# A change to a kernel

A Trainium2 kernel in raw Bass. Each change is traced through the code before it is run; then its result is given, and at the end why.

## The inputs

From the reference program:

~~~python
D_MODEL = 1024
BATCH = 1
SEQ = 256
DEPTH = 1
HEAD_DIM = 64
MIX_WIDTH = D_MODEL
A_WIDTH = D_MODEL // 4
A_HEADS = A_WIDTH // HEAD_DIM
A_DK = HEAD_DIM
A_DV = HEAD_DIM
B_WIDTH = D_MODEL // 2
B_BLOCKS = B_WIDTH // HEAD_DIM
B_CONV = 4
LRU_C = 8.0
C_WIDTH = MIX_WIDTH - A_WIDTH - B_WIDTH
C_HEADS = C_WIDTH // HEAD_DIM
C_DV = HEAD_DIM
C_DK = C_DV // 2
C_GATE_RANK = 16
C_GATE_NORM = 16.0
CHUNK = 64
D_FF = 2688
FFN_CONV = 3
EPS = 1e-6
F_FLOOR = 1e-20
IN_SIZES = (A_HEADS * A_DK, A_HEADS * A_DK, A_HEADS * A_DV, A_HEADS * A_DV,
            B_WIDTH, B_WIDTH,
            C_HEADS * C_DK, C_HEADS * C_DK, C_WIDTH, C_WIDTH, C_GATE_RANK)
IN_SPLITS = tuple(int(s) for s in np.cumsum(IN_SIZES)[:-1])
IN_COLS = int(sum(IN_SIZES))
DEPTH_2 = 2
BLK = 128
GRID_W = 64
WIN_HEADS = 4
WIN_KV_HEADS = 2
WINDOW = 128
MLA_HEADS = 4
MLA_Q_RANK = 256
MLA_KV_RANK = 128
MLA_NOPE = 64
MLA_ROPE = 32
MLA_V = 64
AX_HEADS = 4
AX_KV_HEADS = 2
DIFF_HEADS = 4
DIFF_QK = 32
def setup_inputs(seed=0):
    out = dict(first_inputs(seed))
    for name, value in second_inputs(seed + 1).items():
        if name != "x":
            out[name + "_2"] = value
    return out
def setup_inputs(seed=0):
    import zlib
    import numpy as np
    out = dict(_drawn_inputs(seed))
    spreads = {}
    factors = {'hgrn_norm': 3.765,
     'rg_b_a': 8.0,
     'rg_b_x': 4.866,
     'gla_b_gate': 4.128,
     'gla_norm': 3.719,
     'win_sink_2': 8.0,
     'mla_q_norm_2': 8.0,
     'mla_kv_norm_2': 8.0,
     'ax_q_norm_2': 8.0,
     'ax_k_norm_2': 8.0,
     'diff_subln_2': 8.0}
    for name, (base, spread) in spreads.items():
        noise = np.random.default_rng([zlib.crc32(name.encode()), seed]).standard_normal(out[name].shape)
        drawn = base * np.exp(spread * noise) if base else spread * noise
        out[name] = jnp.asarray(drawn.astype(out[name].dtype))
    for name, factor in factors.items():
        out[name] = (out[name] * factor).astype(out[name].dtype)
    return out
~~~

## The kernel

This version passes the check below. Parts that the changes do not touch are left out, as marked.

~~~python
from contextlib import ExitStack
import numpy as np
import concourse.bass as bass
from concourse import mybir
from concourse.alu_op_type import AluOpType as ALU
F32 = mybir.dt.float32
BF16 = mybir.dt.bfloat16
I32 = mybir.dt.int32
F32R = mybir.dt.float32r
ACT = mybir.ActivationFunctionType
X = mybir.AxisListType.X
P = 128
S = 256
M = S // P
# ... lines 15 to 51 left out
def groups_of(f):
    body = FFN_TILES[f] - TAIL
    first = 2 + body % 2
    starts = [0] + list(range(first, body, 2))
# ... lines 56 to 107 left out
class Signal:
    def __init__(self, sem):
        self.sem, self.n, self.at, self.counted = sem, 0, {}, False
    def one(self, event=None, by=1):
        self.n += by
        self.at[event] = self.n
        return by
    def dma(self, event=None):
        return self.one(event, 16)
    def __getitem__(self, event):
        return self.at[event] if self.counted else 1
class Rehearsal:
    def __getattr__(self, name):
        return lambda *args, **kw: self
def program(nc, A, C, out):
    ctx = ExitStack()
    with ctx:
        def sb(name, shape, dt=F32):
            return ctx.enter_context(nc.sbuf_tensor(name, shape, dt))
        bank = [ctx.enter_context(nc.psum_tensor(f"bank{i}", [P, HALF], F32)) for i in range(8)]
        signals = []
        def signal(name):
# ... lines 130 to 136 stand in the diff
        norm_rows_loaded, gains_loaded = signal("norm_rows_loaded"), signal("layer_gains_loaded")
        up_weights_loaded, stored = signal("mla_weights_loaded"), signal("output_stored")
        wt_loaded = [signal(f"weights_loaded{i}") for i in range(2)]
        dn_loaded = [signal(f"down_loaded{i}") for i in range(2)]
        wt_high, wt_low_v, wt_low_p = signal("weights_high"), signal("weights_low_vector"), signal("weights_low_pool")
        dn_high, dn_low = signal("down_high"), signal("down_low")
        t_done, tok_done = signal("feature_product_done"), signal("token_product_done")
        gate_done, up_done, down_done, sum_done = (signal(n) for n in ("gate_done", "up_done", "down_done", "ffn_sum_done"))
        conv_a, conv_v, nonlin_done, prod_done, prod_high, prod_low = (signal(n) for n in (
            "conv_begun", "conv_tap_done", "nonlin_done", "product_done", "product_high", "product_low"))
        tok_gate_up, act_turned = signal("token_gate_up_done"), signal("act_transposed")
        x_added, var_done, dev_done, scale_done = (signal(n) for n in ("x_added", "variance_done", "deviation_done", "scale_done"))
        normed_a, normed_v = signal("normed_scalar"), signal("normed_vector")
        h_turned = signal("h_transposed")
        h_high, h_low = signal("h_high"), signal("h_low")
        cleared_p, first_cols_turned, first_cols_ok = signal("cleared"), signal("mix_gain_transposed"), signal("mix_gain_copied")
        cols_turned, cols_ok = signal("columns_transposed"), signal("columns_copied")
        t_copied_v, t_copied_a = signal("features_copied_vector"), signal("features_copied_scalar")
        tok_copied_a = signal("tokens_copied_scalar")
        softplus_ok, lb_exp, lb_ok, lb_diff = signal("softplus_done"), signal("bound_exp"), signal("bound_done"), signal("bound_diff")
        forget_sig, key_sig, forget_in = signal("forget_sigmoid"), signal("key_sigmoid"), signal("forget_scaled")
# ... lines 158 to 203 left out
        par1 = sb("par1", [P, 60])
# ... lines 205 to 263 left out
        def col(name, i=0, count=1):
            return par1[:, PAR_AT[name] + i:PAR_AT[name] + i + count]
# ... lines 266 to 325 left out
        def cols_source(c):
            kind, st, j = CHUNKS[c]
            w, c0 = {"t": (A["w_in"][0], (T_ORDER * 2)[j]), "tok": (A["w_in"][0], TOK_ORDER[j % 4]),
                     "out": (A["w_out"][0], j * WCOLS), "in2": (A["w_in_2"][st], STARTS2[j]),
                     "out2": (A["w_out_2"][st], j * WCOLS)}[kind]
            return w[:, c0:c0 + width_of(c)].rearrange("(k p) n -> p k n", p=P)
        def pair_source(c, w):
            _, f, j = CHUNKS[c]
            if f == 0:
                m = (A["ffn_w_gate"], A["ffn_w_val"])[w][0][:, j * P:(j + 1) * P]
            else:
                m = A["ffn_w_gu_2"][(f - 1) // 2, (f - 1) % 2][:, w * DFF2 + j * P:w * DFF2 + (j + 1) * P]
            return m.rearrange("(k p) n -> p k n", p=P)
        def down_source(g):
            f = max(i for i in range(len(FFN_FIRST)) if FFN_FIRST[i] <= g)
            m = A["ffn_w_down"][0] if f == 0 else A["ffn_w_down_2"][(f - 1) // 2, (f - 1) % 2]
# ... lines 342 to 395 left out
        def sync_program(sp):
            def load_cols(c):
                if c >= 2:
                    wait_low(sp, c - 2)
                sp.dma_start(cols_view(st_gu[c % 2], c), cols_source(c)).then_inc(wt_loaded[c % 2].sem, wt_loaded[c % 2].dma(c))
            def load_pair(c):
                wait_low(sp, c - 2)
                ld = wt_loaded[c % 2]
                sp.dma_start(pair_view(st_gu[c % 2], c)[:, 0], pair_source(c, 0)).then_inc(ld.sem, ld.dma())
                sp.dma_start(pair_view(st_gu[c % 2], c)[:, 1], pair_source(c, 1)).then_inc(ld.sem, ld.dma(c))
            def load_down(g):
                if g >= 2:
                    sp.wait_ge(dn_low.sem, dn_low[g - 2])
                ld = dn_loaded[g % 2]
                sp.dma_start(st_dn[g % 2][:, :], down_source(g)).then_inc(ld.sem, ld.dma(g))
            def ffn_first_loads(f):
                for j in range(2):
                    load_pair(CHUNK_NO["ffn", f, j])
                if f in (2, 4):
                    sp.wait_ge(up_proj.sem, up_proj[(f - 2) // 2, 1])
                for j in range(2):
                    load_down(tile_no(f, j))
            def norm_rows(i):
                sp.wait_ge(normed_v.sem, normed_v[i - 1, 1, 1])
                if i == 2:
                    sp.dma_start(gb[:, 0, :], all_partitions(A["norm_final"], D)).then_inc(norm_rows_loaded.sem, norm_rows_loaded.dma(i))
                else:
                    for w, name in enumerate(("ln_g_2", "ln_b_2")):
                        sp.dma_start(gb[:, w, :], all_partitions(A[name][(i - 3) // 3, (i - 3) % 3], D)).then_inc(
                            norm_rows_loaded.sem, norm_rows_loaded.dma(i))
            def ffn_loads(f):
                for j0 in range(2, FFN_TILES[f], 2):
                    here = range(j0, min(j0 + 2, FFN_TILES[f]))
                    if j0 == 6:
                        norm_rows({0: 2, 1: 3, 2: 5, 3: 6, 4: 8}[f])
                    if f == 0 and j0 == 8:
                        sp.dma_start(win_bias, C["win_bias"]).then_inc(bias_loaded.sem, bias_loaded.dma())
                    if f == 0 and j0 == 12:
                        sp.dma_start(dif_bias, C["dif_bias"]).then_inc(bias_loaded.sem, bias_loaded.dma())
                    if f == 0 and j0 == 16:
                        sp.dma_start(rope, C["rope"].rearrange("p m a b -> p m (a b)")).then_inc(bias_loaded.sem, bias_loaded.dma("all"))
                        layer_vectors(0)
                    for j in here:
                        load_pair(CHUNK_NO["ffn", f, j])
                    for j in here:
                        load_down(tile_no(f, j))
            def layer_vectors(l):
                for name in ("mla_q_norm_2", "mla_kv_norm_2", "ax_q_norm_2", "ax_k_norm_2", "diff_subln_2", "win_sink_2"):
                    sp.dma_start(gv[name], all_partitions(A[name][l], gv[name].shape[1])).then_inc(gains_loaded.sem, gains_loaded.dma())
# ... lines 445 to 451 stand in the diff
                v = A[name]
                v = v if len(v.shape) == 1 else (v.rearrange("a n -> (a n)") if len(v.shape) == 2 else v.rearrange("a b n -> (a b n)"))
                sp.dma_start(rows[PAR_AT[name]:PAR_AT[name] + count, :], v.rearrange("(a n) -> a n", n=P)).then_inc(rows_loaded.sem, rows_loaded.dma())
            sp.dma_start(rows2[0:3 * FT1, :], A["ffn_conv_w"].rearrange("a b n -> (a b n)").rearrange("(a n) -> a n", n=P)).then_inc(
                rows_loaded.sem, rows_loaded.dma())
            sp.dma_start(rows2[3 * FT1:4 * FT1, :], A["ffn_conv_b"].rearrange("a n -> (a n)").rearrange("(a n) -> a n", n=P)).then_inc(
                rows_loaded.sem, rows_loaded.dma("all"))
            load_cols(1)
            sp.wait_ge(cleared_p.sem, cleared_p["gates"])
            for g, name in enumerate(("rg_w_a", "rg_w_x")):
                for two in range(2):
                    sp.dma_start(wab[g][two * 64:two * 64 + 64, :, two * 64:two * 64 + 64],
                                 A[name][0].rearrange("(b t) i j -> t i b j", t=2)[two]).then_inc(gates_loaded.sem, gates_loaded.dma())
            sp.dma_start(wup[0:LR_RANK, :], A["gla_w_gate_up"][0]).then_inc(gates_loaded.sem, gates_loaded.dma("all"))
            sp.dma_start(masks, C["masks"].bitcast(F32)).then_inc(mask_loaded.sem, mask_loaded.dma())
            sp.dma_start(keep, C["keep"]).then_inc(mask_loaded.sem, mask_loaded.dma())
            sp.dma_start(gain_bc[:, 0:256], all_partitions(A["hgrn_norm"][0], 256)).then_inc(mask_loaded.sem, mask_loaded.dma())
            sp.dma_start(gain_bc[:, 256:512], all_partitions(A["gla_norm"][0], 256)).then_inc(mask_loaded.sem, mask_loaded.dma("all"))
            for c in range(2, CHUNK_NO["ffn", 0, 0]):
                load_cols(c)
            sp.wait_ge(lru_state.sem, lru_state[3])
            sp.dma_start(gb[:, 0, :], all_partitions(A["norm_ffn"][0], D)).then_inc(norm_rows_loaded.sem, norm_rows_loaded.dma(1))
            ffn_first_loads(0)
            sp.wait_ge(h_low.sem, h_low[1, 1, 1])
            ffn_loads(0)
            for l in range(LAYERS):
# ... lines 478 to 481 left out
                for j in range(2):
                    load_cols(CHUNK_NO["out2", l, j])
                sp.wait_ge(dn_low.sem, dn_low[tile_no(1 + 2 * l, FT2 - 1)])
                sp.dma_start(wuq3, A["mla_w_uq_2"][l].rearrange("(k p) n -> p k n", p=P)).then_inc(up_weights_loaded.sem, up_weights_loaded.dma())
                sp.dma_start(wukv2, A["mla_w_ukv_2"][l]).then_inc(up_weights_loaded.sem, up_weights_loaded.dma(l))
                norm_rows(4 + 3 * l)
                for j in range(2, 4):
                    load_cols(CHUNK_NO["out2", l, j])
                ffn_first_loads(2 + 2 * l)
                if l + 1 < LAYERS:
                    sp.wait_ge(h_low.sem, h_low[("mix", l), 1, 1])
                    layer_vectors(l + 1)
                ffn_loads(2 + 2 * l)
            for m in range(M):
                for h in range(2):
                    sp.wait_ge(normed_v.sem, normed_v[LAST, m, h])
                    sp.dma_start(out[0, m * P:(m + 1) * P, h * HALF:(h + 1) * HALF], x[:, m, h * HALF:(h + 1) * HALF]).then_inc(
                        stored.sem, stored.dma((m, h)))
            sp.wait_ge(stored.sem, stored[1, 1])
        def pool_program(pool):
            def weights_low(c):
# ... lines 503 to 513 stand in the diff
                if lev > 2:
                    pool.wait_ge(scored.sem, scored[lev - 2, 1])
                pool.tensor_tensor(ks[:, z], gk, e3, ALU.mult).then_inc(k_decayed.sem, k_decayed.one(lev))
            for lev in range(1, LEV_N):
                k_factors(lev)
                if lev == 6:
                    pool.wait_ge(lru_gate_ok.sem, lru_gate_ok[1, 1])
                    pool.tensor_tensor(gi, gi, xc, ALU.mult).then_inc(lru_gx.sem, lru_gx.one(0))
            pool.wait_ge(lru_root.sem, lru_root[0])
            pool.wait_ge(lru_gx.sem, lru_gx[0])
            pool.tensor_tensor(ra, ra, gi, ALU.mult).then_inc(lru_u.sem, lru_u.one(0))
            pool.wait_ge(lru_state.sem, lru_state[3])
            pool.wait_ge(lru_gelu.sem, lru_gelu[0])
            pool.tensor_tensor(gi, gi, gbt, ALU.mult).then_inc(lru_out.sem, lru_out.one(0))
            pool.wait_ge(mask_loaded.sem, mask_loaded["all"])
            for m in range(M):
                pool.wait_ge(gate_silu.sem, gate_silu[m])
                pool.tensor_tensor(sil[:, m, :], sil[:, m, :], gain_bc, ALU.mult).then_inc(gate_gained.sem, gate_gained.one(m))
            def axial_gains(l):
                pool.wait_ge(proj_a.sem, proj_a[l, len(STARTS2) - 1])
                pool.wait_ge(proj_v.sem, proj_v[l, len(STARTS2) - 1])
                pool.wait_ge(lat_ok.sem, lat_ok[l])
# ... lines 536 to 570 left out
            for l in range(LAYERS):
                for j in range(2):
                    weights_low(CHUNK_NO["out2", l, j])
# ... lines 574 to 578 left out
        def tensor_program(pe):
            def mm3(o, lhs, rhs, start, stop, **kw):
                pe.matmul(o, lhs[0], rhs[0], start=start, stop=False, **kw)
                pe.matmul(o, lhs[0], rhs[1], start=False, stop=False, **kw)
                return pe.matmul(o, lhs[1], rhs[0], start=False, stop=stop, **kw)
            def turn(src, event, m):
                for q in range(2):
                    if isinstance(event, int):
                        pe.wait_ge(normed_v.sem, normed_v[event, m, q])
                    for k in range(4 * q, 4 * q + 4):
                        t = pe.transpose(turn_bank(event, m, q)[:, (k % 4) * P:(k % 4 + 1) * P], src[:, m, k * P:(k + 1) * P], ident[:, :])
                    t.then_inc(h_turned.sem, h_turned.one((event, m, q)))
            def wait_h(event, m, k):
                if k % 4 == 0:
                    pe.wait_ge(h_low.sem, h_low[event, m, k // 4])
            def first_norm():
                for j in range(KD // 2):
                    if j == 0:
                        pe.wait_ge(normed_a.sem, normed_a[0, 0, 0])
                        pe.wait_ge(normed_v.sem, normed_v[0, 1, 0])
                    if j == 2:
                        pe.wait_ge(normed_a.sem, normed_a[0, 1, 1])
                    for z in range(2):
# ... lines 602 to 610 stand in the diff
                i.then_inc(t_done.sem, t_done.one((c, z)))
            def token_half(c, m, o, event=None):
                hv, lv = cols_view(high_of(c), c), cols_view(low_of(c), c)
                ms_ = slice(m * P, (m + 1) * P)
                wait_low(pe, c)
                for k in range(KD):
                    if event is not None:
                        wait_h(event, m, k)
                    i = mm3(o, (xTh[:, k, ms_], xTl[:, k, ms_]), (hv[:, k, :], lv[:, k, :]), k == 0, k == KD - 1)
                i.then_inc(tok_done.sem, tok_done.one((c, m)))
            def token_chunk(c, out_of):
                for m in range(M):
                    token_half(c, m, out_of(m))
            def out_product(kind, st, event=None):
                for m, j in ((0, 0), (1, 0), (0, 1), (1, 1), (0, 2), (0, 3), (1, 2), (1, 3)):
                    token_half(CHUNK_NO[kind, st, j], m, bank[2 * m + j // 2][:, (j % 2) * WCOLS:(j % 2 + 1) * WCOLS],
                               event if j == 0 else None)
            def gate_up(f, j, event=None):
                g, c = tile_no(f, j), CHUNK_NO["ffn", f, j]
                gate, up = bank[4 + g % 2], bank[6 + g % 2]
                hv, lv = pair_view(high_of(c), c), pair_view(low_of(c), c)
# ... lines 632 to 685 left out
                    turn_products(tile_no(f, 1))
                    down(f, 0, 1)
                    for m in range(M):
                        down(f, 1, m)
                    body = body[1:]
                for here in body:
                    for j in here:
                        gate_up(f, j, i if j == 0 else None)
                    for j in here:
                        for m in range(M):
                            down(f, j, m)
                for j in tail:
                    gate_up(f, j)
                for m in range(M):
                    for j in tail:
                        down(f, j, m)
            pe.wait_ge(ident_loaded.sem, ident_loaded[0])
            pe.wait_ge(mix_gain_loaded.sem, mix_gain_loaded[0])
            pe.transpose(bank[0][:, 0:8], rows[0:8, :], ident[0:8, 0:8]).then_inc(first_cols_turned.sem, first_cols_turned.one(0))
            first_norm()
            pe.wait_ge(rows_loaded.sem, rows_loaded["all"])
# ... lines 707 to 714 stand in the diff
            pe.wait_ge(t_copied_v.sem, t_copied_v["q0"])
            t_block(2, 0, 4)
            pe.wait_ge(t_copied_a.sem, t_copied_a["q1"])
            t_block(2, 1, 5)
            pe.wait_ge(t_copied_v.sem, t_copied_v["f0"])
            wait_low(pe, 3)
            for k in range(KD):
                i = mm3(bank[6][0:P, 0:S], (hi_gu[1][:, :].rearrange("p (k n) -> p k n", k=KD)[:, k, 0:P],
                                            lo_gu[1][:, :].rearrange("p (k n) -> p k n", k=KD)[:, k, 0:P]),
                        (xTh[:, k, :], xTl[:, k, :]), k == 0, k == KD - 1)
            i.then_inc(t_done.sem, t_done.one((3, 0)))
            pe.wait_ge(t_copied_v.sem, t_copied_v["lr"])
            pe.wait_ge(gates_loaded.sem, gates_loaded["all"])
            pe.wait_ge(t_copied_a.sem, t_copied_a["f1"])
            pe.matmul(bank[7][:, 0:S], wup[0:LR_RANK, :], lr[0:LR_RANK, :], start=True, stop=True).then_inc(z_done.sem, z_done.one(0))
            def chunk(j):
                c = 4 + j
                if j < 4:
                    for z in range(2):
                        if j == 0:
                            pe.wait_ge(t_copied_v.sem, t_copied_v["lr"])
# ... lines 736 to 738 left out
                        t_block(c, z, 6 + z)
# ... lines 740 to 827 left out
            def mixers(l):
                free = {6: (h_low, (3 + 3 * l, 1, 0)), 7: (h_low, (3 + 3 * l, 1, 1))}
# ... lines 830 to 943 left out
                out_product("out2", l, ("mix", l))
            for l in range(LAYERS):
                ffn(1 + 2 * l, 2 + 3 * l, x)
                mixers(l)
                ffn(2 + 2 * l, 4 + 3 * l, x)
        def scalar_program(act):
            def weights_high(c):
                act.wait_ge(wt_loaded[c % 2].sem, wt_loaded[c % 2][c])
                used = before_in_ring(c)
                if used is not None and used >= 0:
                    wait_used(act, used)
                act.activation(split_view(high_of(c), c), split_view(st_gu[c % 2], c), ACT.Copy).then_inc(wt_high.sem, wt_high.one(c))
            def down_weights_high(g):
                act.wait_ge(dn_loaded[g % 2].sem, dn_loaded[g % 2][g])
                if g >= RING:
                    wait_down(act, g - RING)
                act.activation(hi_dn[g % RING][:, :], st_dn[g % 2][:, :], ACT.Copy).then_inc(dn_high.sem, dn_high.one(g))
            def turned_high(event, m):
                for q in range(2):
                    act.wait_ge(h_turned.sem, h_turned[event, m, q])
                    act.activation(hT_quad(xTh, m, q), turn_bank(event, m, q)[:, :].rearrange("p (a b) -> p a b", a=4), ACT.Copy).then_inc(
# ... lines 965 to 976 stand in the diff
                    for z in range(2):
                        i = act.activation(hi[:, z * S:(z + 1) * S], bank[4 + j][:, z * S:(z + 1) * S], ACT.Copy, scale=col("norm_mix", 2 * j + z))
                    i.then_inc(h_high.sem, h_high.one((0, j)))
            def norm(i):
                for m in range(M):
                    act.wait_ge(var_done.sem, var_done[i, m])
                    act.activation(sd[:, m:m + 1], ms[:, m:m + 1], ACT.Sqrt).then_inc(dev_done.sem, dev_done.one((i, m)))
                    if i != LAST:
                        turned_high(i, m)
            def first_downs(f):
                if f % 2 == 0:
                    last = CHUNK_NO["out" if f == 0 else "out2", 0 if f == 0 else (f - 2) // 2, 3]
                    act.wait_ge(tok_done.sem, tok_done[last, 1])
                for j in range(2):
                    down_weights_high(tile_no(f, j))
            def ffn(f):
                tiles = FFN_TILES[f]
                act.preload_act_table(ACT.Gelu_apprx_tanh if f == 0 else ACT.Silu)
                by_tokens = BY_TOKENS if f else 0
                for m in range(M):
                    for g in range(tile_no(f, 0), tile_no(f, by_tokens)):
# ... lines 998 to 1001 left out
                for j in range(by_tokens):
                    g = tile_no(f, j)
                    act.wait_ge(act_turned.sem, act_turned[g])
                    act.activation(actTh[:, g % RING, :], bank[4 + g % 2][:, S:2 * S], ACT.Copy).then_inc(prod_high.sem, prod_high.one(g))
                    weights_high(CHUNK_NO["ffn", f, j] + 2)
                    for jd in downs_after(f, j):
                        down_weights_high(tile_no(f, jd))
                for j in range(by_tokens, tiles):
                    g = tile_no(f, j)
                    t, gate = g % 2, bank[4 + g % 2]
                    act.wait_ge(gate_done.sem, gate_done[g])
                    if f == 0:
                        act.activation(conv[:, t, :], gate[:, 0:S], ACT.Identity, scale=parc[:, 2, j:j + 1], bias=parc[:, 3, j:j + 1]).then_inc(
                            conv_a.sem, conv_a.one(g))
                        act.wait_ge(conv_v.sem, conv_v[g, 0])
                        act.activation(nonlin[:, t, :], conv[:, t, :], ACT.Gelu_apprx_tanh).then_inc(nonlin_done.sem, nonlin_done.one(g))
                    else:
                        act.activation(nonlin[:, t, :], gate[:, 0:S], ACT.Silu).then_inc(nonlin_done.sem, nonlin_done.one(g))
                    act.wait_ge(prod_done.sem, prod_done[g])
                    act.activation(actTh[:, g % RING, :], act32[:, t, :], ACT.Copy).then_inc(prod_high.sem, prod_high.one(g))
                    if CHUNK_NO["ffn", f, j] + 2 < len(CHUNKS):
                        weights_high(CHUNK_NO["ffn", f, j] + 2)
                    for jd in downs_after(f, j):
                        down_weights_high(tile_no(f, jd))
# ... lines 1026 to 1037 stand in the diff
            act.activation(spl, col("rg_lambda", 0, 4), ACT.Exp, scale=-1.0).then_inc(own_a.sem, own_a.one())
            act.wait_ge(lb_diff.sem, lb_diff[0])
            act.activation(lb, lbt, ACT.Exp).then_inc(lb_exp.sem, lb_exp.one(0))
            act.wait_ge(own_a.sem, own_a.n)
            act.activation(spl, spl, ACT.Ln, bias=1.0).then_inc(own_a.sem, own_a.one())
            act.wait_ge(own_a.sem, own_a.n)
            act.activation(spl, spl, ACT.Copy, scale=-8.0).then_inc(softplus_ok.sem, softplus_ok.one(0))
            act.wait_ge(t_done.sem, t_done[0, 1])
            act.activation(gq[:, 1, :], bank[5][:, 0:S], ACT.Copy).then_inc(t_copied_a.sem, t_copied_a.one("q1"))
            weights_high(2)
            act.wait_ge(t_done.sem, t_done[1, 1])
            act.activation(zf[:, 1, :], bank[7][:, 0:S], ACT.Copy).then_inc(t_copied_a.sem, t_copied_a.one("f1"))
            weights_high(3)
            act.wait_ge(t_copied_v.sem, t_copied_v["f0"])
            act.wait_ge(t_copied_a.sem, t_copied_a["f1"])
            act.activation(ee[:, 0:512], zf.rearrange("p a b -> p (a b)"), ACT.Sigmoid).then_inc(forget_sig.sem, forget_sig.one(0))
            act.activation(gk[:, 0:2, :], zf, ACT.Sigmoid, scale=-1.0).then_inc(key_sig.sem, key_sig.one(0))
            act.wait_ge(t_done.sem, t_done[2, 1])
            act.activation(gk[:, 2, :], bank[5][:, 0:S], ACT.Copy).then_inc(t_copied_a.sem, t_copied_a.one("k2"))
            weights_high(4)
            weights_high(5)
            act.wait_ge(z_in.sem, z_in[0])
# ... lines 1060 to 1075 left out
            def chunk(j):
                c = 4 + j
                if j < 4:
                    for z in range(2):
                        b = 2 * (j % 2) + z
                        act.wait_ge(t_done.sem, t_done[c, z])
                        act.activation(xp(b)[:, 3:3 + S] if j < 2 else gbt[:, b, :], bank[6 + z][:, 0:S], ACT.Copy).then_inc(
                            t_copied_a.sem, t_copied_a.one((c, z)))
                else:
                    for m in range(M):
                        act.wait_ge(tok_done.sem, tok_done[c, m])
                        act.activation(ig[:, m, (j - 4) * 256:(j - 3) * 256], bank[6 + m][:, 0:WCOLS], ACT.Copy).then_inc(
# ... lines 1088 to 1103 left out
            for lev in range(LEV_N):
# ... lines 1105 to 1111 left out
                if lev < LEV_N - 1:
                    weights_high(lev + 6)
# ... lines 1114 to 1137 left out
            act.activation(xTh[:, 2:6, :], gi, ACT.Copy).then_inc(lru_high.sem, lru_high.one(0))
# ... lines 1139 to 1141 left out
            for j, dst in enumerate((0, 1, 6, 7)):
                act.wait_ge(heads_turned.sem, heads_turned[j])
                act.activation(xTh[:, dst, :], bank[4 + j][:, 0:S], ACT.Copy).then_inc(heads_high.sem, heads_high.one(j))
            for j in range(2, 4):
                weights_high(CHUNK_NO["out", 0, j])
            act.preload_act_table(ACT.Sqrt)
            for j in range(2):
                weights_high(CHUNK_NO["ffn", 0, j])
# ... lines 1150 to 1153 left out
            def mixers(l):
                act.wait_ge(lam_sum.sem, lam_sum[l])
                act.activation(lexp, lsum, ACT.Exp).then_inc(lam_exp.sem, lam_exp.one(l))
                def project(j):
# ... lines 1158 to 1160 left out
                    act.activation(proj[:, 1, STARTS2[j]:STARTS2[j] + width], bank[b0 + 1][:, 0:width], ACT.Copy).then_inc(proj_a.sem, proj_a.one((l, j)))
                def qk_transposes(kind):
# ... lines 1163 to 1167 left out
                    for w, (dst, vs) in enumerate(((q_, qv), (k_, kv))):
                        for p0 in range(0, len(vs), 2):
# ... lines 1170 to 1172 left out
                            i = act.activation(dst[0:dim, p0:p0 + 2, :], bank[b][0:dim, :].rearrange("p (a b) -> p a b", a=2), ACT.Copy)
# ... lines 1174 to 1191 left out
                def probabilities(u):
# ... lines 1193 to 1197 left out
                    act.activation(ptb[:, i2, 0:w], bank[2 + i2][:, 0:w], ACT.Copy).then_inc(prob_copied.sem, prob_copied.one((l, u)))
# ... lines 1199 to 1208 left out
                def latents_T():
                    for j in range(3):
                        act.wait_ge(lat_turned.sem, lat_turned[l, j])
                        act.activation(cT[:, j, :], bank[6 + j % 2][:, 0:S], ACT.Copy).then_inc(lat_copied.sem, lat_copied.one((l, j)))
                def up_projections(m):
                    act.wait_ge(up_proj.sem, up_proj[l, m])
                    kv4 = bank[7][:, :].rearrange("p (h d) -> p h d", d=128)
                    act.activation(n[:, m, 0:384], bank[6][:, 0:384], ACT.Copy)
                    act.activation(mkk[:, m, :, 0:NOPE], kv4[:, :, 0:NOPE], ACT.Copy)
                    act.activation(mv_[:, m, :, :], kv4[:, :, NOPE:128], ACT.Copy).then_inc(up_copied.sem, up_copied.one((l, m)))
                turn = [0]
                for j in range(len(STARTS2)):
                    project(j)
                    if j + 2 < len(STARTS2):
                        weights_high(CHUNK_NO["in2", l, j + 2])
                    if j == 3:
                        qk_transposes("win")
                    if j >= len(STARTS2) - 2:
                        weights_high(CHUNK_NO["out2", l, j - len(STARTS2) + 2])
# ... lines 1228 to 1248 left out
                for j in range(2, 4):
                    weights_high(CHUNK_NO["out2", l, j])
                for j in range(2):
                    weights_high(CHUNK_NO["ffn", 2 + 2 * l, j])
# ... lines 1253 to 1261 left out
        def vector_program(dve):
            def weights_low(c):
                if c in low_by_pool:
                    return
                dve.wait_ge(wt_high.sem, wt_high[c])
                dve.tensor_tensor(split_view(low_of(c), c), split_view(st_gu[c % 2], c), split_view(high_of(c), c).bitcast(F32), ALU.subtract).then_inc(
                    wt_low_v.sem, wt_low_v.one(c))
# ... lines 1269 to 1274 left out
            def turned_low(event, m):
                for q in range(2):
                    dve.wait_ge(h_high.sem, h_high[event, m, q])
                    dve.tensor_tensor(hT_quad(xTl, m, q), turn_bank(event, m, q)[:, :].rearrange("p (a b) -> p a b", a=4),
                                      hT_quad(xTh, m, q).bitcast(F32), ALU.subtract).then_inc(h_low.sem, h_low.one((event, m, q)))
# ... lines 1280 to 1284 left out
            def statistics(i, m, h):
                if i > 0:
                    dve.wait_ge(x_added.sem, x_added[i, m, h])
                dve.bn_stats(stats[:, m, h, :], x[:, m, h * HALF:(h + 1) * HALF]).then_inc(own_v.sem, own_v.one())
# ... lines 1289 to 1319 left out
            def norm(i, begun=False):
# ... lines 1321 to 1323 left out
                for h in range(2):
                    if not (begun and h == 0):
                        statistics(i, 0, h)
                variance(i, 0)
                normalize(i, 0)
                if not begun:
                    add(i, 1, 0)
                if i != LAST:
                    turned_low(i, 0)
                add(i, 1, 1)
                for h in range(2):
                    if not (begun and h == 0):
                        statistics(i, 1, h)
                variance(i, 1)
                normalize(i, 1)
                if i != LAST:
                    turned_low(i, 1)
            def begin_norm(i):
                for m in range(M):
                    add(i, m, 0)
                    statistics(i, m, 0)
            def first_norm():
                def scales(m):
# ... lines 1347 to 1357 stand in the diff
                dve.wait_ge(scale_done.sem, scale_done[0, 1])
                dve.tensor_scalar(n[:, 1, 0:HALF], x[:, 1, 0:HALF], rs[:, 1:2], None, ALU.mult).then_inc(normed_v.sem, normed_v.one((0, 1, 0)))
                for j in range(KD // 2):
                    hi, lo = hT_pair(xTh, j), hT_pair(xTl, j)
                    dve.wait_ge(h_high.sem, h_high[0, j])
                    for z in range(2):
                        zs = slice(z * S, (z + 1) * S)
                        i = dve.scalar_tensor_tensor(out=lo[:, zs], in0=bank[4 + j][:, zs], scalar=col("norm_mix", 2 * j + z), in1=hi[:, zs].bitcast(F32),
                                                     op0=ALU.mult, op1=ALU.subtract)
                    i.then_inc(h_low.sem, h_low.one((0, j)))
            def first_downs(f):
                for j in range(2):
                    down_weights_low(tile_no(f, j))
            def ffn(f):
                tiles = FFN_TILES[f]
                by_tokens = BY_TOKENS if f else 0
                for m in range(M):
                    for g in range(tile_no(f, 0), tile_no(f, by_tokens)):
                        ts = slice(m * P, (m + 1) * P)
                        dve.wait_ge(nonlin_done.sem, nonlin_done[g, m])
                        dve.scalar_tensor_tensor(out=act32[:, g % 2, ts], in0=nonlin[:, g % 2, ts], scalar=0.5, in1=bank[(4, 6)[m] + g % 2][:, P:2 * P],
                                                 op0=ALU.mult, op1=ALU.mult).then_inc(prod_done.sem, prod_done.one((g, 0) if m == 0 else g))
                for j in range(by_tokens):
# ... lines 1381 to 1384 left out
                    weights_low(CHUNK_NO["ffn", f, j] + 2)
                    for jd in downs_after(f, j):
                        down_weights_low(tile_no(f, jd))
                for j in range(by_tokens, tiles):
                    g = tile_no(f, j)
                    t, gate, up = g % 2, bank[4 + g % 2], bank[6 + g % 2]
                    if f == 0:
                        for tap in (1, 0):
                            lag = 2 - tap
                            cs = conv[:, t, lag:S]
                            if tap == 1:
                                dve.wait_ge(conv_a.sem, conv_a[g])
                            else:
                                dve.wait_ge(conv_v.sem, conv_v[g, 1])
                            dve.scalar_tensor_tensor(out=cs, in0=gate[:, 0:S - lag], scalar=parc[:, tap, j:j + 1], in1=cs,
                                                     op0=ALU.mult, op1=ALU.add).then_inc(conv_v.sem, conv_v.one((g, tap)))
                    dve.wait_ge(nonlin_done.sem, nonlin_done[g])
                    dve.wait_ge(up_done.sem, up_done[g])
                    dve.scalar_tensor_tensor(out=act32[:, t, :], in0=nonlin[:, t, :], scalar=1.0 if f == 0 else 0.5, in1=up[:, 0:S],
                                             op0=ALU.mult, op1=ALU.mult).then_inc(prod_done.sem, prod_done.one(g))
                    dve.wait_ge(prod_high.sem, prod_high[g])
                    dve.tensor_tensor(actTl[:, g % RING, :], act32[:, t, :], actTh[:, g % RING, :].bitcast(F32), ALU.subtract).then_inc(
                        prod_low.sem, prod_low.one(g))
                    if CHUNK_NO["ffn", f, j] + 2 < len(CHUNKS):
# ... lines 1409 to 1415 stand in the diff
            dve.tensor_copy(par1[:, 8:N_PAR], bank[0][:, 8:N_PAR])
            dve.tensor_copy(parc[:, :, :].rearrange("p a b -> p (a b)"), bank[0][:, P:P + 4 * FT1]).then_inc(cols_ok.sem, cols_ok.one(0))
            dve.wait_ge(cols_ok.sem, cols_ok[0])
            bounds = col("hgrn_lower_bounds", 0, 2)
            dve.tensor_tensor(lbt, bounds, bounds, ALU.subtract).then_inc(lb_diff.sem, lb_diff.one(0))
            dve.wait_ge(lb_exp.sem, lb_exp[0])
            dve.reciprocal(lbt, lb).then_inc(own_v.sem, own_v.one())
            own()
            dve.tensor_tensor(lbt, lb, lbt, ALU.mult).then_inc(own_v.sem, own_v.one())
            own()
            dve.tensor_tensor(lb, lbt, lbt, ALU.subtract).then_inc(own_v.sem, own_v.one())
            own()
            dve.tensor_scalar(oml, lb, -1.0, 1.0, ALU.mult, ALU.add).then_inc(lb_ok.sem, lb_ok.one(0))
            dve.wait_ge(t_done.sem, t_done[0, 0])
            dve.tensor_copy(gq[:, 0, :], bank[4][:, 0:S]).then_inc(t_copied_v.sem, t_copied_v.one("q0"))
            weights_low(2)
            dve.wait_ge(t_done.sem, t_done[1, 0])
            dve.tensor_copy(zf[:, 0, :], bank[6][:, 0:S]).then_inc(t_copied_v.sem, t_copied_v.one("f0"))
            weights_low(3)
            dve.wait_ge(t_done.sem, t_done[2, 0])
            dve.tensor_scalar(gq[:, 2, :], bank[4][:, 0:S], 32 ** -0.5, None, ALU.mult).then_inc(t_copied_v.sem, t_copied_v.one("q2"))
            dve.wait_ge(t_done.sem, t_done[3, 0])
            dve.tensor_copy(lr[0:LR_RANK, :], bank[6][0:LR_RANK, 0:S]).then_inc(t_copied_v.sem, t_copied_v.one("lr"))
            weights_low(4)
            weights_low(5)
# ... lines 1441 to 1515 left out
            for lev in range(LEV_N):
# ... lines 1517 to 1530 left out
                if not last:
                    weights_low(lev + 6)
# ... lines 1533 to 1567 left out
            for j in range(2, 4):
                weights_low(CHUNK_NO["out", 0, j])
            weights_low(CHUNK_NO["ffn", 0, 0])
            begin_norm(1)
            weights_low(CHUNK_NO["ffn", 0, 1])
# ... lines 1573 to 1576 left out
            def mixers(l):
# ... lines 1578 to 1674 left out
                for j in range(len(STARTS2)):
                    project(j)
                    if j + 2 < len(STARTS2):
                        weights_low(CHUNK_NO["in2", l, j + 2])
# ... lines 1679 to 1715 left out
                for j in range(2, 4):
                    weights_low(CHUNK_NO["out2", l, j])
                weights_low(CHUNK_NO["ffn", 2 + 2 * l, 0])
                begin_norm(4 + 3 * l)
                weights_low(CHUNK_NO["ffn", 2 + 2 * l, 1])
# ... lines 1721 to 1759 left out
~~~

## The check

Each version is built for the chip and then run in the instruction-level simulator with its race detector on. The run must end, and the outputs must be finite and agree with the reference within bounds. A version can fail by a data race, a semaphore race, a deadlock, NaN or inf, wrong values, a read of memory that it has not written, or a refusal by the build. The simulator fills memory that was never written with NaN and refuses most reads of bytes that still belong to an earlier tile.

## Change 1, to the kernel above

~~~diff
--- before.py
+++ after.py
@@ -130,7 +130,7 @@
             signals.append(Signal(ctx.enter_context(nc.semaphore(name))))
             return signals[-1]
         own_v, own_a, own_p = signal("vector_own"), signal("scalar_own"), signal("pool_own")
-        x_loaded, ident_loaded = signal("x_loaded"), signal("identity_loaded")
+        x_loaded, ident_loaded = [signal(f"x_loaded{m}") for m in range(M)], signal("identity_loaded")
         mix_gain_loaded, rows_loaded = signal("mix_gain_loaded"), signal("rows_loaded")
         gates_loaded, mask_loaded = signal("gate_weights_loaded"), signal("masks_loaded")
         bias_loaded = signal("biases_loaded")
@@ -445,7 +445,7 @@
                 sp.dma_start(gv["lam"], all_partitions(A["diff_lambda_2"][l].rearrange("a b -> (a b)"), 128)).then_inc(gains_loaded.sem, gains_loaded.dma())
                 sp.dma_start(gv["init"], all_partitions(C["lam_init"][l], 2)).then_inc(gains_loaded.sem, gains_loaded.dma(l))
             for m in range(M):
-                sp.dma_start(x[:, m, :], A["x"][0, m * P:(m + 1) * P, :]).then_inc(x_loaded.sem, x_loaded.dma(m))
+                sp.dma_start(x[:, m, :], A["x"][0, m * P:(m + 1) * P, :]).then_inc(x_loaded[m].sem, x_loaded[m].dma(0))
             sp.dma_start(ident[:, :], C["ident"]).then_inc(ident_loaded.sem, ident_loaded.dma(0))
             load_cols(0)
             for name, count in PARS[1:]:
@@ -503,11 +503,11 @@
                 pool.wait_ge(wt_high.sem, wt_high[c])
                 pool.tensor_tensor(split_view(low_of(c), c), split_view(st_gu[c % 2], c), split_view(high_of(c), c).bitcast(F32), ALU.subtract).then_inc(
                     wt_low_p.sem, wt_low_p.one(c))
-            weights_low(0)
             for g in range(2):
                 pool.memset(wab[g], 0.0).then_inc(cleared_p.sem, cleared_p.one("gates" if g == 1 else None))
             pool.memset(zeros[:, :], 0.0).then_inc(cleared_p.sem, cleared_p.one("zeros"))
             pool.memset(xpv, 0.0).then_inc(cleared_p.sem, cleared_p.one("xp"))
+            weights_low(0)
             def k_factors(lev):
                 z = lev % 2
                 pool.wait_ge(decay_ok.sem, decay_ok[lev])
@@ -602,9 +602,11 @@
                         for m in range(M):
                             t = pe.transpose(bank[4 + j][:, z * S + m * P:z * S + (m + 1) * P], n[:, m, (2 * j + z) * P:(2 * j + z + 1) * P], ident[:, :])
                     t.then_inc(h_turned.sem, h_turned.one((0, j)))
-            def t_block(c, z, b):
+            def t_block(c, z, b, first=False):
                 wait_low(pe, c)
                 for k in range(KD):
+                    if first and k % 2 == 0:
+                        pe.wait_ge(h_low.sem, h_low[0, k // 2])
                     i = mm3(bank[b][:, 0:S], (hi_gu[c % 2][:, :].rearrange("p (k n) -> p k n", k=KD)[:, k, z * P:(z + 1) * P],
                                               lo_gu[c % 2][:, :].rearrange("p (k n) -> p k n", k=KD)[:, k, z * P:(z + 1) * P]),
                             (xTh[:, k, :], xTl[:, k, :]), k == 0, k == KD - 1)
@@ -707,8 +709,7 @@
             pe.wait_ge(first_cols_ok.sem, first_cols_ok[0])
             pe.transpose(bank[0][:, 0:N_PAR], rows[0:N_PAR, :], ident[0:N_PAR, 0:N_PAR])
             pe.transpose(bank[0][:, P:P + 4 * FT1], rows2[0:4 * FT1, :], ident[0:4 * FT1, 0:4 * FT1]).then_inc(cols_turned.sem, cols_turned.one(0))
-            pe.wait_ge(h_low.sem, h_low[0, 3])
-            t_block(0, 0, 4)
+            t_block(0, 0, 4, first=True)
             t_block(0, 1, 5)
             t_block(1, 0, 6)
             t_block(1, 1, 7)
@@ -965,12 +966,18 @@
                         h_high.sem, h_high.one((event, m, q)))
             def first_norm():
                 for m in range(M):
+                    act.wait_ge(x_loaded[m].sem, x_loaded[m][0])
                     act.wait_ge(var_done.sem, var_done[0, m])
                     act.activation(sd[:, m:m + 1], ms[:, m:m + 1], ACT.Sqrt).then_inc(dev_done.sem, dev_done.one((0, m)))
                     act.wait_ge(scale_done.sem, scale_done[0, m])
                     for q in ((0, 1) if m == 0 else (1,)):
                         qs_ = slice(q * HALF, (q + 1) * HALF)
                         act.activation(n[:, m, qs_], x[:, m, qs_], ACT.Copy, scale=rs[:, m:m + 1]).then_inc(normed_a.sem, normed_a.one((0, m, q)))
+                    if m == 0:
+                        act.wait_ge(first_cols_turned.sem, first_cols_turned[0])
+                        act.activation(par1[:, 0:8], bank[0][:, 0:8], ACT.Copy).then_inc(first_cols_ok.sem, first_cols_ok.one(0))
+                weights_high(0)
+                act.wait_ge(first_cols_ok.sem, first_cols_ok[0])
                 for j in range(KD // 2):
                     hi = hT_pair(xTh, j)
                     act.wait_ge(h_turned.sem, h_turned[0, j])
@@ -1026,12 +1033,7 @@
                 act.preload_act_table(ACT.Sqrt)
             act.dma_start(rows[0:8, :], A["norm_mix"].rearrange("a n -> (a n)").rearrange("(a n) -> a n", n=P)).then_inc(
                 mix_gain_loaded.sem, mix_gain_loaded.dma(0))
-            weights_high(0)
-            act.wait_ge(first_cols_turned.sem, first_cols_turned[0])
-            act.activation(par1[:, 0:8], bank[0][:, 0:8], ACT.Copy).then_inc(first_cols_ok.sem, first_cols_ok.one(0))
             act.preload_act_table(ACT.Sqrt)
-            act.wait_ge(x_loaded.sem, x_loaded[1])
-            act.wait_ge(first_cols_ok.sem, first_cols_ok[0])
             first_norm()
             weights_high(1)
             act.wait_ge(cols_ok.sem, cols_ok[0])
@@ -1347,11 +1349,13 @@
                     one = slice(m, m + 1)
                     dve.wait_ge(dev_done.sem, dev_done[0, m])
                     dve.reciprocal(rs[:, one], sd[:, one]).then_inc(scale_done.sem, scale_done.one((0, m)))
+                dve.wait_ge(x_loaded[0].sem, x_loaded[0][0])
                 statistics(0, 0, 0)
                 statistics(0, 0, 1)
                 variance(0, 0)
+                dve.wait_ge(x_loaded[1].sem, x_loaded[1][0])
+                statistics(0, 1, 0)
                 scales(0)
-                statistics(0, 1, 0)
                 statistics(0, 1, 1)
                 variance(0, 1)
                 scales(1)
@@ -1409,7 +1413,6 @@
                         weights_low(CHUNK_NO["ffn", f, j] + 2)
                     for jd in downs_after(f, j):
                         down_weights_low(tile_no(f, jd))
-            dve.wait_ge(x_loaded.sem, x_loaded[1])
             first_norm()
             weights_low(1)
             dve.wait_ge(cols_turned.sem, cols_turned[0])
~~~

### Trace

1. The hunks in order.
- `x_loaded` becomes a list of two signals, `x_loaded0` and `x_loaded1`.
- The SP load of `x[:, m, :]` increments `x_loaded[m]` under event 0.
- On Pool, `weights_low(0)` moves behind the memsets of `wab`, `zeros` and `xpv`.
- `t_block` gains `first`, which waits on `h_low[0, k // 2]` at even k.
- The wait on `h_low[0, 3]` goes, and the first `t_block(0, 0, 4)` passes `first=True`.
- ACT `first_norm` gains the `x_loaded[m]` wait, the copy of `bank[0][:, 0:8]` into `par1` after the m = 0 work, `weights_high(0)` and the wait on `first_cols_ok`.
- Those lines leave the ACT prologue, with its `x_loaded` wait.
- DVE `first_norm` gains two `x_loaded` waits, and `statistics(0, 1, 0)` moves ahead of `scales(0)`.
- The old DVE `x_loaded` wait goes.

2. Does the split count work? `dma(0)` calls `one(0, 16)`, so each signal ends at n = 16 with at[0] = 16, and each has one DMA behind it. `x_loaded[m][0]` returns 16 on the counted pass and 1 on the rehearsal. A wait of 16 on a semaphore that one DMA feeds means all of that DMA's data has landed, as the Trainium skill says on its DMA page, "DMA: Bandwidth & Descriptors". Both signals go through `signal(...)`, so they are in `signals`. The printed uses are all converted. One more semaphore is taken; the total cannot be formed because lines 158 to 203 are left out.

3. Who reads x before it lands? On DVE, `statistics(0, 0, h)` reads `x[:, 0]` behind `x_loaded[0]`, while `statistics(0, 1, 0)` and the later `tensor_scalar` on `x[:, 1, 0:HALF]` follow the wait on `x_loaded[1]`. On ACT, `n[:, m, qs_]` is made from `x[:, m, qs_]` behind `act.wait_ge(x_loaded[m].sem, x_loaded[m][0])`. Every first reader has its own wait.

4. Does the moved `statistics(0, 1, 0)` disturb anything? It writes `stats[:, 1, 0, :]`, which is disjoint from the bytes of m = 0. It increments `own_v`, whose increments come from DVE in program order. The body of `variance` is left out; its printed call order is still after both halves of its m. `scales(0)` waits for `dev_done[0, 0]`, then writes `rs[:, 0:1]`. `scales` does not read `stats`.

5. Could DVE and ACT block each other? DVE issues the statistics of m = 0 and `variance(0, 0)`, waits for `x_loaded[1]`, runs one statistic, then waits for `dev_done[0, 0]`. ACT for m = 0 needs `x_loaded[0]` and `var_done[0, 0]`, gives `dev_done[0, 0]`, and waits for `scale_done[0, 0]`, which `scales(0)` gives. ACT next writes `n[:, 0, 0:512]` and `n[:, 0, 512:1024]`, so `normed_a` is 1, then 2. It then waits for `first_cols_turned[0]`. PE gives that after `ident_loaded` and `mix_gain_loaded` alone. The latter's DMA is issued by ACT before `first_norm`, so no cycle forms there.
For m = 1, DVE needs only `dev_done[0, 1]`, and ACT gets `var_done[0, 1]` without anything further from PE. `normed_a` reaches 3.

6. Does `weights_high(0)` arrive too late for someone ahead of it? It waits for `wt_loaded[0]`, filled by `load_cols(0)`, which SP issues with no low-weight wait. Pool's `weights_low(0)` waits on `wt_high[0]`, and SP's `load_cols(2)` waits for low 0 later. The PE path before `wait_low(pe, 0)` consists of transposes that need `normed_a`, `normed_v`, `rows_loaded` and `first_cols_ok`. ACT gives `first_cols_ok` before `weights_high(0)`. SP's `cleared_p["gates"]` wait depends only on Pool memsets, which now stand in front. `rows_loaded` completes on SP before that wait. No instruction in this chain waits on a later one of its own.

7. Is `bank[0]` safe in the new position? PE writes columns 0 to 7 and then increments `first_cols_turned`. ACT reads behind that wait. PE's next writes there, `rows[0:N_PAR, :]` and `rows2`, stand behind `pe.wait_ge(first_cols_ok.sem, first_cols_ok[0])`. PE meanwhile writes banks 4 to 7, so no bank is shared with the ACT copy. The copy goes from PSUM to SBUF in fp32, which is legal.

8. Who reads `par1[:, 0:8]`? ACT's `scale=col("norm_mix", 2 * j + z)` stands after ACT's own `first_cols_ok` wait, which closes the same-engine read of a fresh scalar. DVE reads the same columns after `h_high[0, j]`, and ACT increments that after its wait. The two readers are ordered. The later DVE write covers only columns 8 and up.

9. The staged wait is the sharpest point. At k = 0, PE passes on `h_low[0, 0]` and starts accumulating in `bank[4][:, 0:S]` while DVE may still read `bank[5]` to `bank[7]`. Has every reader left bank 4? For j = 0, ACT reads `bank[4 + 0]`, then increments `h_high[0, 0]`; DVE waits for it, reads `bank[4]` for z = 0 and 1, and increments `h_low[0, 0]` on the z = 1 instruction. The z = 0 instruction is earlier in the same strict FIFO; the passing consumers take the same increment, but the question deserves its own footing. VectorE's next op does not start until the pipe empties except when not held, and the skill gives that as no visibility fence.

10. That last point is settled on completion order. The Trainium skill's PSUM page calls the ScalarE and VectorE queues strict FIFO and says engine-attached updates fire on instruction completion, so z = 1 completing stands behind z = 0 in the queue. Both read bank 4 and write adjacent halves of the same pair. For j = 3 the old `h_low[0, 3]` wait leaned on exactly this pair, so the change adds no new kind of dependence, only the same one at j = 0, 1, 2.

11. Do the matmul operands match the waits? k = 0 and 1 take `h_low[0, 0]`; k = 2 and 3 take `[0, 1]`; k = 6 and 7 take `[0, 3]`. Transposes of j read columns `(2 * j + z) * P` of `n` and the results go to `hT_pair(xTh, j)`, whose body is left out; its two S-wide halves and the gain column `2 * j + z` agree with k = 2j + z. After k = 6 PE has passed `[0, 3]`, so `t_block(0, 1, 5)` and banks 6 and 7 start with all readers gone. In bank 4 only one accumulation group is open, started at k = 0.

12. Pool's reorder leaves the counts of `cleared_p` alone, since no increment on that signal moved relative to another. `weights_low(0)` shares no bytes with `wab`, `zeros` or `xpv` by name. Activation tables: `Sqrt` is preloaded before `first_norm`, and the `Copy` calls inside are filler present in every set.

13. Weighing: no suspicion led to a failure. The riskiest new access is PE writing bank 4 at k = 0 with only `h_low[0, 0]` awaited; `i.then_inc(h_low.sem, h_low.one((0, j)))` behind DVE's last read of that bank closes it. What remains is the unseen semaphore total and the unseen helpers. The forecast is a pass.

Verdict before the run: it passes the check (chance of passing: 90 in 100).

### Result

The version passed the check. It also gave the right result on a Trainium2 chip.

## Why change 1 passed

A near version failed with a semaphore race:

~~~text
SemaphoreRace: Activation (I-10324) waits for semaphore $103 x_loaded >= 16, which can be met by SP (I-15118) (incremented it to 16) and also by SP (I-15119) (incremented it to 32): on hardware the wait may pass after either.
~~~

From that version to this one:

~~~diff
--- before.py
+++ after.py
@@ -131,5 +131,5 @@
             return signals[-1]
         own_v, own_a, own_p = signal("vector_own"), signal("scalar_own"), signal("pool_own")
-        x_loaded, ident_loaded = signal("x_loaded"), signal("identity_loaded")
+        x_loaded, ident_loaded = [signal(f"x_loaded{m}") for m in range(M)], signal("identity_loaded")
         mix_gain_loaded, rows_loaded = signal("mix_gain_loaded"), signal("rows_loaded")
         gates_loaded, mask_loaded = signal("gate_weights_loaded"), signal("masks_loaded")
@@ -446,5 +446,5 @@
                 sp.dma_start(gv["init"], all_partitions(C["lam_init"][l], 2)).then_inc(gains_loaded.sem, gains_loaded.dma(l))
             for m in range(M):
-                sp.dma_start(x[:, m, :], A["x"][0, m * P:(m + 1) * P, :]).then_inc(x_loaded.sem, x_loaded.dma(m))
+                sp.dma_start(x[:, m, :], A["x"][0, m * P:(m + 1) * P, :]).then_inc(x_loaded[m].sem, x_loaded[m].dma(0))
             sp.dma_start(ident[:, :], C["ident"]).then_inc(ident_loaded.sem, ident_loaded.dma(0))
             load_cols(0)
@@ -967,5 +967,5 @@
             def first_norm():
                 for m in range(M):
-                    act.wait_ge(x_loaded.sem, x_loaded[m])
+                    act.wait_ge(x_loaded[m].sem, x_loaded[m][0])
                     act.wait_ge(var_done.sem, var_done[0, m])
                     act.activation(sd[:, m:m + 1], ms[:, m:m + 1], ACT.Sqrt).then_inc(dev_done.sem, dev_done.one((0, m)))
@@ -1350,9 +1350,9 @@
                     dve.wait_ge(dev_done.sem, dev_done[0, m])
                     dve.reciprocal(rs[:, one], sd[:, one]).then_inc(scale_done.sem, scale_done.one((0, m)))
-                dve.wait_ge(x_loaded.sem, x_loaded[0])
+                dve.wait_ge(x_loaded[0].sem, x_loaded[0][0])
                 statistics(0, 0, 0)
                 statistics(0, 0, 1)
                 variance(0, 0)
-                dve.wait_ge(x_loaded.sem, x_loaded[1])
+                dve.wait_ge(x_loaded[1].sem, x_loaded[1][0])
                 statistics(0, 1, 0)
                 scales(0)
~~~

The change lets normalisation of rows 0 to 127 begin before rows 128 to 255 have landed, and the near version broke in the wait for half of `x`. Two SP loads fill `x[:, 0, :]` and `x[:, 1, :]`. With a single `x_loaded`, they raise one semaphore to 16 and then 32, and a wait for 16 does not name the first load: either DMA's increments can fill it.

The near version waited `act.wait_ge(x_loaded.sem, x_loaded[m])`, which is 16 at m = 0. The message reports that an Activation wait for `x_loaded >= 16` can be met by SP (I-15118) or SP (I-15119). The DMA page gives the same rule: two DMAs in flight that share a semaphore can satisfy an intermediate count before the first has fully landed.

Here `.then_inc(x_loaded[m].sem, x_loaded[m].dma(0))` gives each load its own semaphore, so 16 is that load's full count. DVE waits on `x_loaded[0]` before `statistics(0, 0, 0)` and on `x_loaded[1]` before `statistics(0, 1, 0)`; ACT waits on `x_loaded[m]` before reading `x[:, m, qs_]`. The kernel before the change kept one semaphore but waited only for `x_loaded[1]`, the full 32, which both loads must supply.

The trace in hindsight. The forecast was right. Step 2 decided it: one DMA behind each signal and a wait for its full 16. Step 3 placed a wait before each reader. Step 13 ranked PE's early write to bank 4 as riskiest, while the near version failed on the split load count.

Step 9's "DVE may still read `bank[5]` to `bank[7]`" holds, since the wait on `h_low[0, 0]` covers bank 4 alone. Step 6 is false in one sentence, "`rows_loaded` completes on SP before that wait": SP only issues those loads before the `cleared_p` wait, and nothing there makes them land first. Issuing them is all that its argument against a deadlock needs.

Steps 4 and 11 leaned on the left-out bodies of `variance` and `hT_pair`, and step 2 on an unseen semaphore total. The pass settles the total and, for the simulator's rules, the staged `h_low` waits.

To carry over. When a wait for several DMAs is split so that work starts after the first, check that each DMA awaited singly has its own semaphore, or that every increment the wait does not count is ordered after the wait or after the increments it counts, and that every reader waits for that DMA's full count, or for an increment that another engine makes after its own wait for it.
